# A change to a kernel

A Trainium2 kernel in raw Bass. Each change is traced through the code before it is run; then its result is given, and at the end why.

## The inputs

From the reference program:

~~~python
D_MODEL = 1024
BATCH = 1
SEQ = 256
DEPTH = 2
GDN_HEADS = 8
GDN_DK = 128
GDN_DV = 128
GDN_QK = GDN_HEADS * GDN_DK
GDN_WIDTH = GDN_HEADS * GDN_DV
GDN_CONV_CH = 2 * GDN_QK + GDN_WIDTH
CONV_WIDTH = 5
CHUNK = 64
DIFF_HEADS = 8
DIFF_DH = 64
DIFF_DV = 2 * DIFF_DH
DIFF_QK = DIFF_HEADS * 2 * DIFF_DH
DIFF_WIDTH = DIFF_HEADS * DIFF_DV
Q_BLOCK = 128
ROPE_THETA = 500000.0
ROPE_DIM = DIFF_DH // 4
EPS = 1e-6
_SEG = (GDN_QK, GDN_QK, GDN_WIDTH, 4 * GDN_HEADS, GDN_WIDTH,
        DIFF_QK, DIFF_QK, DIFF_WIDTH, DIFF_WIDTH, D_MODEL, D_MODEL)
N_IN = sum(_SEG)
SPLIT_IDX = tuple(sum(_SEG[:i + 1]) for i in range(len(_SEG) - 1))
DEPTH_2 = 1
MIX_WIDTH = D_MODEL
POOL_WIDTH = MIX_WIDTH // 2
POOL_WINDOWS = (2, 4, 8, 16)
N_POOL_GROUPS = len(POOL_WINDOWS)
POOL_GROUP_DIM = POOL_WIDTH // N_POOL_GROUPS
ATTN_WIDTH = MIX_WIDTH - POOL_WIDTH
HEAD_DIM = 64
N_ATTN_HEADS = ATTN_WIDTH // HEAD_DIM
DILATED_BRANCHES = ((128, 1), (512, 4), (2048, 16))
ATTN_BLOCK = 128
def setup_inputs(seed=0):
    out = dict(first_inputs(seed))
    for name, value in second_inputs(seed + 1).items():
        if name != "x":
            out[name + "_2"] = value
    return out
def setup_inputs(seed=0):
    import zlib
    import numpy as np
    out = dict(_drawn_inputs(seed))
    spreads = {}
    factors = {'diff_subln_w': 3.834,
     'b_router_2': 2.678,
     'b_gate_up_2': 8.0,
     'b_down_2': 8.0,
     'g_ple_2': 7.592}
    for name, (base, spread) in spreads.items():
        noise = np.random.default_rng([zlib.crc32(name.encode()), seed]).standard_normal(out[name].shape)
        drawn = base * np.exp(spread * noise) if base else spread * noise
        out[name] = __import__('jax').numpy.asarray(drawn.astype(out[name].dtype))
    for name, factor in factors.items():
        out[name] = (out[name] * factor).astype(out[name].dtype)
    return out
~~~

## The kernel

This version passes the check below. Parts that the changes do not touch are left out, as marked.

~~~python
import math
from contextlib import ExitStack
import numpy as np
import concourse.bass as bass
from concourse import mybir
F32 = mybir.dt.float32
I32 = mybir.dt.int32
ALU = mybir.AluOpType
ACT = mybir.ActivationFunctionType
AXX = mybir.AxisListType.X
P = 128
S = 256
NT = S // P
D = 1024
KC = D // P
DEPTH = 2
H = 8
PAIRS = 4
NB = 512
CH = 3 * D
CB = CH // P
TAPS = 5
PAD = TAPS // 2
AB = 3 * D
# ... lines 25 to 28 left out
BASE = 16
# ... lines 30 to 38 left out
ROPE_HALF = 8
NEG = -1e30
DIFF_SCALE = 64 ** -0.5
C_ID, C_TRI, C_STRICT, C_IOTA, C_LVL = 0, 128, 384, 512, 640
# ... lines 43 to 45 left out
C_MISC = C_ID16 + BASE
C_N = C_MISC + 12
V_NORM, V_MIX, V_FFN, V_PLE, V_FIN, V_POOL, V_N = 0, 16, 24, 32, 40, 48, 52
V_BANK = (0, 0, 1)
GATE_BANKS = ((4, 6), (5, 7))
def shape_constants():
    j = np.arange(P)[:, None]
    i = np.arange(P)[None, :]
    c = np.zeros((P, C_N), np.float32)
    c[:, C_ID:C_ID + P] = j == i
    c[:, C_TRI:C_TRI + P] = j <= i
    c[:, C_TRI + P:C_TRI + 2 * P] = j >= i
# ... lines 58 to 69 left out
    inv = np.float64(500000.0) ** (-(np.arange(0, 2 * ROPE_HALF, 2) / (2.0 * ROPE_HALF)))
    c[:, C_MISC:C_MISC + ROPE_HALF] = inv.astype(np.float32)
    for l in range(DEPTH):
        lam = 0.8 - 0.6 * math.exp(-0.3 * l)
# ... lines 74 to 85 left out
    for m in range(512):
# ... lines 87 to 90 left out
        b = dist if dist < 16 else min(31, 16 + int(math.log(dist / 16) / math.log(2048 / 16) * 16))
        oh[b, m] = 1.0
    return {"c_main": c, "c_band": band.reshape(S, 4 * S), "c_count": count.astype(np.float32), "c_bucket": oh}
def block_kernel(nc, a, out):
    ctx = ExitStack()
    with ctx:
        def sb(name, shape, dt=F32):
            return ctx.enter_context(nc.sbuf_tensor(name, shape, dt))
        sems = {}
        def s(name):
            if name not in sems:
                sems[name] = ctx.enter_context(nc.semaphore(name))
# ... lines 103 to 110 stand in the diff
        def await_once(eng, signal):
            for name, signals in ONCE.items():
                if signal in signals:
                    eng.wait_ge(s(name), signals.index(signal) + 1)
        class Steps:
            def __init__(self, eng, name):
                self.eng, self.sem, self.base, self.n = eng, s(name), 0, 0
            def start(self, base):
                self.base, self.n = base, 0
            def do(self, ins):
                self.n += 1
                ins.then_inc(self.sem, 1)
            def fence(self, but=0):
                self.eng.wait_ge(self.sem, self.base + self.n - but)
            def link(self, ins):
                self.do(ins)
                self.fence()
            def ended(self, n):
                assert self.n == n, (self.n, n)
# ... lines 130 to 141 left out
        c_main = sb("c_main_sb", [P, C_N])
        ident = c_main[:, C_ID:C_ID + P]
        tri = c_main[:, C_TRI:C_TRI + 2 * P].rearrange("p (d j) -> p d j", d=2)
        strict = c_main[:, C_STRICT:C_STRICT + P]
        iota = c_main[:, C_IOTA:C_IOTA + P]
        lvl = c_main[:, C_LVL:C_M16].rearrange("p (n d j) -> p n d j", n=TOP, d=2)
        m16 = c_main[:, C_M16:C_BLK].rearrange("p (d j) -> p d j", d=2)
        m_base = c_main[:, C_BLK:C_ID16]
        id16 = c_main[:, C_ID16:C_MISC]
        inv_freq = c_main[:, C_MISC:C_MISC + 8]
        lam_init = c_main[:, C_MISC + 8:C_MISC + 10]
        one_lam = c_main[:, C_MISC + 10:C_MISC + 12]
        ones = sb("ones", [P, P])
        vec = sb("vec", [P, V_N])
        conv_wT = sb("conv_wT", [P, DEPTH * TAPS * CB])
# ... lines 157 to 161 left out
        lam_s, neg_lam = small[:, 28:32], small[:, 32:34]
        st_d, rs_d = small[:, 34:36], small[:, 36:38]
        cosb = sb("cosb", [P, NT, ROPE_HALF])
        sinb = sb("sinb", [P, NT, ROPE_HALF])
        wab = sb("wab", [P, DEPTH * KC * 4 * H])
# ... lines 167 to 172 left out
        R_GDN, R_SUB, R_ALOG, R_DT, R_LAM, R_N = 0, 128, 256, 272, 288, 544
        rows = sb("rows", [P, DEPTH * R_N])
        rounds_i = sb("rounds_i", [P, 1], I32)
        rel = sb("rel", [33, H])
        pos_i = sb("pos_i", [P, NT], I32)
        scratch = nc.dram_tensor("bias_scratch", (H, P, NB), F32).ap()
# ... lines 179 to 192 left out
        def wk(n, k=1):
            return view(W0 + int(n * NB), int(k * NB))
# ... lines 195 to 222 left out
        bucket = wk(13)[0:33, :]
# ... lines 224 to 266 left out
        gatesT = view(8672, 256)
# ... lines 268 to 281 left out
        for pos in range(26):
            slot = pos % LAYER_SLOTS
# ... lines 284 to 287 left out
        LOADED = [DEPTH * n + 1 for n in PER_LAYER]
        def tile_src(l, pos):
            if pos < 6:
                c = pos * NB
            elif pos < 12:
                c = Q_B + (pos - 6) * NB
            elif pos < 16:
                c = (Z_A if pos < 14 else Z_B) + (pos % 2) * NB
            elif pos < 24:
                g, kind = divmod(pos - 16, 4)
# ... lines 298 to 300 left out
            else:
                return a["w_out"][l, :, (pos - 24) * NB:(pos - 23) * NB]
            return a["w_in"][l, :, c:c + NB]
        def tile_read(l, pos):
            if pos < 6:
                return "qkv_ps", l * 12 + 2 * (pos + 1)
            if pos < 12:
                return "seg_ps", l * 12 + 2 * (pos - 5)
            if pos < 16:
                return "z_ps", l * 8 + 2 * (pos - 11)
            if pos < 24:
# ... lines 312 to 342 stand in the diff
                load(dst, src, f"w_in_slot{slot}")
                read[slot] = reader
            for l in range(DEPTH):
# ... lines 346 to 351 stand in the diff
                        sp.wait_ge(s("rows_stored"), 16 * (l + 1))
                        for rows_of, dst, name in ((0, E_all, "g_rows_in"), (4 * H, LT_all, "b_rows_in")):
                            load(dst.rearrange("p h u c -> p (h u c)"),
                                 rows_scratch[rows_of:rows_of + 4 * H, :].rearrange("(o r) c -> o (r c)", o=1).broadcast_to([P, 4 * H * P]), name)
                    if l == 0 and pos == 6:
                        sp.wait_ge(s("bias_rows"), H)
                        for h0, h1 in ((0, 5), (5, H)):
                            load(scratch[h0:h1].rearrange("h p n -> p h n"),
                                 wk(bias_at[h0], h1 - h0).rearrange("p (h n) -> p h n", n=NB), "bias_stored")
            sp.wait_ge(s("z_gated"), 8 * DEPTH)
            load(grow_l, a["final_norm_w"].rearrange("(o n) -> o n", o=1).broadcast_to([P, D]), "fnorm_in")
            for n in range(4):
                load_tile(slot_w(MIX_SLOTS[n]), a["w_in_2"][0, :, n * NB:(n + 1) * NB].rearrange(lay, p=P), MIX_SLOTS[n],
                          ("z2_ps", 2 * (n + 1)))
            read[5] = ("x_added", 4 * DEPTH)
            for n in range(2):
                load_tile(slot_w(MIX_SLOTS[4 + n]), a["w_out_2"][0, :, n * NB:(n + 1) * NB].rearrange(lay, p=P),
                          MIX_SLOTS[4 + n], ("xm_ps", n + 3))
            sp.wait_ge(s("x_added"), 4 * DEPTH)
            load(band, a["c_band"].rearrange("(t p) (g c) -> p t g c", p=P, g=4), "mix_in")
            load(count.rearrange("p (t c) -> p t c", t=NT), a["c_count"].rearrange("(t p) c -> p t c", p=P), "mix_in")
            load(wpool, a["w_pool_2"][0].rearrange("g p c -> p g c"), "mix_in")
            sp.wait_ge(s("bias_stored"), 32)
            sp.wait_ge(s("x_final"), NT)
            for t in range(NT):
                src = bass.AP(scratch.tensor, 255 - t * P, [[NB - 1, P], [P * NB, H], [1, S]])
                load(bias2.rearrange("p (h t k) -> p h t k", h=H, t=NT)[:, :, t, :], src, "mix_in")
            def bias_rows_in(row):
                for g in range(2):
                    load(bpad[32 * g:32 * g + 1, :], row[:, g * D:(g + 1) * D], "bias_in")
            def expert(e, i, slots=range(6)):
                for j in slots:
                    if i is None and j in read:
                        sp.wait_ge(s(read[j][0]), read[j][1])
                    if j < 4:
                        src = gate_up_src[ds(e * D + j * 256, 256), :].rearrange("(p k) n -> p (k n)", k=2)
                    else:
                        src = down_src[ds(e * D + (j - 4) * 512, 512), :].rearrange("(p k) n -> p (k n)", k=4)
                    if i is not None:
                        sp.wait_ge(s({3: "gate_up_ps", 5: "y_ps"}.get(j, f"w_used{j}")), i)
                    load(slot_mem(j), src, f"w_in_slot{j}")
# ... lines 393 to 398 left out
            await_once(sp, "pooled")
            load(grow, a["g_ffn_2"].broadcast_to([P, D]), "g_ffn_in")
            sp.wait_ge(s("x_mixed"), 4)
            load(wr, a["w_router_2"][0].rearrange("(k p) e -> p k e", p=P), "ffn_in")
            load(brow, a["b_router_2"].broadcast_to([P, NE]), "ffn_in")
            load(b_down[0:NE, :], a["b_down_2"][0], "ffn_in")
            expert(0, None, (0, 5))
            load(ptok, a["p_2"][0, 0].rearrange("(t p) c -> p t c", p=P), "ple_in")
            load(grow_l, a["g_final_2"].rearrange("(o n) -> o n", o=1).broadcast_to([P, D]), "ple_in")
# ... lines 408 to 414 left out
            for n in range(2):
                sp.wait_ge(s(f"w_used{n}"), n_items)
                load(slot_w(n), a["w_ple_gate_2"][0, :, n * NB:(n + 1) * NB].rearrange(lay, p=P), f"w_in_slot{n}")
            sp.wait_ge(s("w_used2"), n_items)
            load(slot_mem(2)[:, 0:2048].rearrange("p (k n) -> p k n", k=2), a["w_ple_proj_2"][0].rearrange(lay, p=P), "w_in_slot2")
            for t in range(NT):
                sp.wait_ge(s("y_final"), t + 1)
                load(out[0][t * P:(t + 1) * P, :], x[:, t, :], "stored")
            sp.wait_ge(s("stored"), 16 * NT)
        @block.tensor
        def _(pe):
            def w_wait(l, pos):
                slot, k = LAYER_TILES[pos]
                pe.wait_ge(s(f"w_in_slot{slot}"), 16 * (l * PER_LAYER[slot] + k + 1))
                return slot_w(slot)
            def transpose16(src, n, ready=None, bank=0):
                for t in range(NT):
                    if ready:
                        pe.wait_ge(s(ready[0]), ready[1] + t * ready[2])
                    for kp in range(4):
                        for kk in range(2):
                            last = pe.transpose(pb[bank + kp][:, (2 * kk + t) * P:(2 * kk + t + 1) * P], src(t, 2 * kp + kk), ident)
                        if t == NT - 1:
                            last.then_inc(s("tr_ps"), 1)
                pe.wait_ge(s("tr_act"), 2 * (n + 1))
                pe.wait_ge(s("tr_dve"), 2 * (n + 1))
            def product(dst, lhs, w, n_k=KC):
                for k in range(n_k):
                    mm = pe.matmul(dst, lhs(k), w(k), start=(k == 0), stop=(k == n_k - 1))
# ... lines 444 to 460 stand in the diff
                mm.then_inc(s("ab_ps"), 1)
                for u in range(12):
                    if u % 2 == 0:
                        w = w_wait(l, u // 2)
# ... lines 465 to 469 left out
                    mm.then_inc(s("qkv_ps"), 1)
                    if u == 0:
                        pe.wait_ge(s("rr_in"), NT * (l + 1))
                        for t in range(NT):
# ... lines 474 to 480 stand in the diff
                            pe.matmul(pb[(4, 7)[h % 2]][:, :], rel[:, h:h + 1].broadcast_to([33, P]), bucket,
# ... lines 482 to 487 stand in the diff
                            mm = pe.matmul(pb[5][:, 32 + d * 16:32 + (d + 1) * 16], ones[:, :], g_d, start=True, stop=True)
                        mm.then_inc(s("gcum_ps"), 1)
                    elif u == 3:
# ... lines 491 to 670 left out
                for g in range(2):
# ... lines 672 to 676 left out
                    for kind in range(2):
                        w = w_wait(l, 18 + 4 * g + kind)
                        src = (yaT, ybT)[kind]
# ... lines 680 to 704 left out
            mm.then_inc(once("pool_ps"), 1)
            await_once(pe, "pooled")
# ... lines 707 to 709 left out
            mm.then_inc(once("pmix_ps"), 1)
            await_once(pe, "pmixed")
# ... lines 712 to 744 left out
            pe.wait_ge(s("at_y"), DEPTH * H + PAIRS)
# ... lines 746 to 749 left out
            mm.then_inc(once("boutT_ps"), 1)
            await_once(pe, "boutT")
# ... lines 752 to 760 left out
            mm.then_inc(once("logits_ps"), 1)
            await_once(pe, "mask_sb")
# ... lines 763 to 766 left out
            pe.matmul(pb[1][:, 2 * NE:3 * NE], ones[:, :], msk[:, 1, :], start=False, stop=True).then_inc(once("rank_ps"), 1)
            await_once(pe, "gates_sb")
            for t in range(NT):
                mm = pe.transpose(pb[2][0:NE, t * P:(t + 1) * P], gates[:, t, :], ident)
            mm.then_inc(once("gatesT_ps"), 1)
            await_once(pe, "gatesT")
# ... lines 773 to 847 left out
            mm.then_inc(once("pT_ps"), 1)
            await_once(pe, "pT_sb")
            transpose16(blk(x), 10, ("x_moe", 2, 2))
# ... lines 851 to 860 left out
        def _(act):
            me = Steps(act, "act_steps")
            in_layer = Steps(act, "act_layer_steps")
            in_head = Steps(act, "act_head_steps")
            in_merge = Steps(act, "act_merge_steps")
            def copies16(n, scale, bank=0):
                for j, kp in enumerate((0, 2)):
                    act.wait_ge(s("tr_ps"), 4 * n + kp + 1)
                    for kk in range(2):
                        k = 2 * kp + kk
                        dst, sc = scale(k)
                        last = act.activation(dst, pb[bank + kp][:, kk * S:(kk + 1) * S], ACT.Copy, scale=sc)
# ... lines 873 to 878 left out
                steps.fence()
                ss_rstd(steps)
            def ss_rstd(steps):
                steps.link(act.activation(rstd, ss, ACT.Ln, bias=eps, scale=1.0 / D))
# ... lines 883 to 903 stand in the diff
                in_layer.fence()
                ss_rstd(in_layer)
                act.wait_ge(s("ab_ps"), l + 1)
                act.wait_ge(s("rstd"), l + 1)
                for t in range(NT):
# ... lines 909 to 920 stand in the diff
                        act.wait_ge(s("silu_sb"), l * 12 + u - 1)
                    act.activation(sgm[u % 2], conv_o[u % 2], ACT.Sigmoid).then_inc(s("sgm_sb"), 1)
                def unit_squares(i):
                    act.wait_ge(s("silu_sb"), l * 12 + NORM_UNITS[i] + 1)
# ... lines 925 to 927 left out
                def unit_rnorms(i):
# ... lines 929 to 933 left out
                    act.activation(qk_rn[i % 2], qk_rn[i % 2], ACT.Exp, scale=-0.5).then_inc(s("qk_rn"), 1)
                def decay_exp(n):
                    act.wait_ge(s("gd_diff"), hb + n + 1)
                    act.activation(E_all[:, n], E_all[:, n], ACT.Exp).then_inc(s("gd_ex"), 1)
                for u in range(12):
                    if l == 0 and u in (7, 8):
                        for h in range(4 * (u - 7), 4 * (u - 6)):
                            act.wait_ge(s("bias_ps"), h + 1)
                            act.activation(wk(bias_at[h]), pb[(4, 7)[h % 2]][:, :], ACT.Copy).then_inc(s("bias_rows"), 1)
# ... lines 943 to 947 left out
                act.preload_act_table_set("natural_log_exp_and_others")
                act.wait_ge(s("gcum_cp"), l + 1)
                act.activation(eg[:, :], gcum[:, :], ACT.Exp)
                act.activation(gend[:, :], gend[:, :], ACT.Exp).then_inc(s("gcum_sb"), 1)
                for n in range(4):
                    decay_exp(n)
                for u in range(12):
                    act.wait_ge(s("seg_ps"), l * 12 + u + 1)
                    dst = (qb, kb, vb)[u // 4]
                    act.activation(dst[:, u % 2, (u // 2 % 2) * NB:(u // 2 % 2 + 1) * NB], pb[u % 4][:, :], ACT.Copy,
# ... lines 958 to 983 left out
                def chunk_rstd(n):
# ... lines 985 to 989 left out
                    act.activation(rs_o, rs_o, ACT.Exp, scale=-0.5).then_inc(s("gd_rs"), 1)
# ... lines 991 to 995 left out
                def attention_rstd(n):
                    act.wait_ge(s("at_ss"), hb + n + 1)
                    in_head.link(act.activation(rs_d, st_d, ACT.Ln, bias=eps, scale=1.0 / P))
                    act.activation(rs_d, rs_d, ACT.Exp, scale=-0.5).then_inc(s("at_rs"), 1)
# ... lines 1000 to 1016 left out
                def z_last():
                    in_head.fence()
                    act.activation(mz, mz, ACT.Exp, scale=-1.0).then_inc(s("z_exp"), 1)
# ... lines 1020 to 1069 left out
                for t in range(NT):
                    act.wait_ge(s("x_added"), 4 * l + 2 * (t + 1))
                    square_sum(t)
            me.start(0)
            await_once(act, "mix_gain")
# ... lines 1075 to 1089 left out
            await_once(act, "pool_ps")
            act.activation(pooledT[:, 0:NB], pb[0][:, :], ACT.Copy)
            act.activation(pooledT[:, NB:2 * NB], pb[1][:, :], ACT.Copy).then_inc(once("pooled"), 1)
            await_once(act, "pmix_ps")
# ... lines 1094 to 1096 left out
            last.then_inc(once("pmixed"), 1)
            def pair_qk(i):
                act.wait_ge(s("at_qkT_ps"), DEPTH * H + i + 1)
                if i > 0:
                    act.wait_ge(s("at_s_ps"), 2 * (DEPTH * H + i))
# ... lines 1102 to 1118 left out
            await_once(act, "boutT_ps")
            act.activation(mixT[:, 4:6, :], pb[0][:, :].rearrange("p (k t) -> p k t", k=2), ACT.Copy)
            act.activation(mixT[:, 6:8, :], pb[1][:, :].rearrange("p (k t) -> p k t", k=2), ACT.Copy).then_inc(once("boutT"), 1)
            copies16(9, lambda k: (hT[:, k, :], vec[:, V_FFN + k:V_FFN + k + 1]))
            row_rstd(me, h2, "x_mixed")
            await_once(act, "top_neg")
            for t in range(NT):
                last = act.activation(gates[:, t, :], logits[:, t, :], ACT.Exp, bias=rt[:, t:t + 1])
            last.then_inc(once("gate_exp"), 1)
            await_once(act, "gatesT_ps")
            act.activation(gatesT[0:NE, :], pb[2][0:NE, 0:2 * P], ACT.Copy).then_inc(once("gatesT"), 1)
# ... lines 1130 to 1135 left out
            act.preload_act_table_set("sigmoid_and_others")
# ... lines 1137 to 1148 left out
            act.preload_act_table_set("natural_log_exp_and_others")
            await_once(act, "pT_ps")
            act.activation(pT, pb[3][:, :].rearrange("p (k t) -> p k t", k=2), ACT.Copy).then_inc(once("pT_sb"), 1)
            copies16(10, lambda k: (hT[:, k, :], vec[:, V_PLE + k:V_PLE + k + 1]))
            row_rstd(me, xn3, "x_moe")
            def last_rstd(t):
                act.wait_ge(s("x_ple"), 2 * (t + 1))
                me.link(act.activation(xn3[:, t, :], x[:, t, :], ACT.Square, accum_out=ss[:, t:t + 1]))
                me.link(act.activation(rstd[:, t:t + 1], ss[:, t:t + 1], ACT.Ln, bias=eps, scale=1.0 / D))
                act.activation(rstd[:, t:t + 1], rstd[:, t:t + 1], ACT.Exp, scale=-0.5).then_inc(s("rstd"), 1)
            for u in range(4):
                act.wait_ge(s("ple_low"), u + 1)
                me.link(act.activation(pl[u], pl[u], ACT.Exp, scale=-1.0))
                me.link(act.activation(pl[u], pl[u], ACT.Ln, bias=one1))
                act.activation(pl[u], pl[u], ACT.Exp, scale=-1.0).then_inc(s("ple_exp"), 1)
# ... lines 1164 to 1167 left out
        def _(dve):
            me = Steps(dve, "dve_steps")
            in_layer = Steps(dve, "dve_layer_steps")
            in_conv = Steps(dve, "dve_conv_steps")
            in_diff = Steps(dve, "dve_diff_steps")
            in_dil = Steps(dve, "dve_dil_steps")
            in_moe = Steps(dve, "dve_moe_steps")
            def copies16(n, scale, bank=0):
                for kp in (1, 3):
                    dve.wait_ge(s("tr_ps"), 4 * n + kp + 1)
                    for kk in range(2):
                        dst, sc = scale(2 * kp + kk)
                        src = pb[bank + kp][:, kk * S:(kk + 1) * S]
                        last = dve.tensor_copy(dst, src) if sc is None else dve.tensor_scalar(dst, src, sc, None, ALU.mult)
                    last.then_inc(s("tr_dve"), 1)
            def normed(dst, n, row, signal):
                dve.wait_ge(s("rstd"), n)
                for t in range(NT):
                    dve.scalar_tensor_tensor(dst[:, t, :], x[:, t, :], rstd[:, t:t + 1], row, ALU.mult, ALU.mult).then_inc(s(signal), 1)
            me.do(dve.memset(small[:, :], EPS))
            me.do(dve.memset(ones[:, :], 1.0))
# ... lines 1189 to 1228 stand in the diff
                hb = l * H
                copies16(4 * l, lambda k: (hT[:, k, :], vec[:, l * KC + V_NORM + k:l * KC + V_NORM + k + 1]), 4)
                dve.wait_ge(s("rstd"), l + 1)
                for t in range(NT):
                    dve.tensor_scalar(rr_in[:, t, :], ones[:, :], rstd[:, t:t + 1], None, ALU.mult).then_inc(s("rr_in"), 1)
# ... lines 1234 to 1239 stand in the diff
                in_layer.do(dve.tensor_scalar(ab_t[:, 0], z, 0.0, None, ALU.max))
                in_layer.link(dve.tensor_scalar(ab_t[:, 2], z, -1.0, None, ALU.mult))
                dve.tensor_tensor(ab_t[:, 1], z, ab_t[:, 2], ALU.min).then_inc(s("ab_neg"), 1)
                dve.wait_ge(s("ab_exp"), l + 1)
                in_layer.do(dve.tensor_scalar(ab[:, 0:2], ab[:, 0:2], 1.0, None, ALU.add))
                in_layer.link(dve.tensor_tensor(ab_t[:, 0], ab_t[:, 0], ab_t[:, 1], ALU.add))
# ... lines 1246 to 1251 stand in the diff
                                      rr.unsqueeze(1).broadcast_to([P, 2, S]), ALU.mult).then_inc(s("qkv_sb"), 1)
                def conv_unit(u):
                    dve.wait_ge(s("qkv_sb"), l * 12 + u + 1)
                    if u >= 2:
                        dve.wait_ge(s("silu_sb"), l * 12 + u - 1)
                    for j in range(TAPS):
                        for m in range(2):
                            b = 2 * u + m
                            src, dst = conv_b[:, b, j:j + S], conv_o[u % 2][:, m * S:(m + 1) * S]
                            c = l * (TAPS * CB) + j * CB + b
                            w = conv_wT[:, c:c + 1]
                            if j == 0:
                                in_conv.do(dve.tensor_scalar(dst, src, w, None, ALU.mult))
                                continue
                            in_conv.fence(1)
                            ins = dve.scalar_tensor_tensor(dst, src, w, dst, ALU.mult, ALU.add)
                            if j == TAPS - 1 and m == 1:
# ... lines 1269 to 1278 left out
                for u in range(12):
# ... lines 1280 to 1284 left out
                    if u == 2:
                        dve.wait_ge(s("gcum_ps"), l + 1)
                        in_layer.link(dve.tensor_copy(gcum[:, :], pb[5][:, 0:32]))
                        dve.tensor_tensor(gend[:, :], pb[5][:, 32:64], gcum[:, :], ALU.subtract).then_inc(s("gcum_cp"), 1)
# ... lines 1289 to 1295 left out
                def rotate(t4):
                    v4 = t4.rearrange("p t (g c) -> p t g c", g=16)
                    x1, x2 = v4[:, :, :, 0:ROPE_HALF], v4[:, :, :, ROPE_HALF:2 * ROPE_HALF]
                    for t in range(NT):
                        cs = cosb[:, t:t + 1, :].broadcast_to([P, 16, ROPE_HALF])
                        sn = sinb[:, t:t + 1, :].broadcast_to([P, 16, ROPE_HALF])
# ... lines 1302 to 1305 left out
                        in_layer.do(dve.tensor_tensor(x1[:, t], rp[0][:, t], rp[1][:, t], ALU.subtract))
                        ins = dve.tensor_tensor(x2[:, t], rp[2][:, t], rp[3][:, t], ALU.add)
# ... lines 1308 to 1323 left out
                def gram_decay(n):
# ... lines 1325 to 1330 left out
                    dve.tensor_tensor(E4, E4, kk4[:, 1:2].broadcast_to([P, 2, NT, P]), ALU.mult).then_inc(s("gd_kkd"), 1)
# ... lines 1332 to 1338 left out
                def invert_base(n0, n1):
                    a, b = 2 * n0, 2 * n1
                    in_layer.link(dve.tensor_copy(Uc[:, :, a:b, :], id16.unsqueeze(1).unsqueeze(1).broadcast_to([P, 2, b - a, BASE])))
                    def row_copies(i):
                        w = BASE - 1 - i
                        for d in range(2):
                            row, lo = (i, i + 1) if d == 0 else (BASE - 1 - i, 0)
# ... lines 1346 to 1406 left out
                def beta_kv(n):
                    kv = units(pb[4][:, :])
                    dve.wait_ge(s("gd_kv_ps"), hb + n + 1)
                    dve.tensor_tensor(vbeta.rearrange("p (d t) c -> p d t c", d=2),
                                      kv.rearrange("p (s t) c -> p s t c", s=2)[:, 1:2].broadcast_to([P, 2, NT, P]),
                                      ab[:, 0:2, :, n:n + 1].broadcast_to([P, 2, NT, P]), ALU.mult).then_inc(s("gd_vb"), 1)
# ... lines 1413 to 1453 left out
                def chunk_vnew(n):
                    dve.wait_ge(s("gd_ws_ps"), hb + n + 1)
                    dve.tensor_tensor(us[:, 1:3, :], us[:, 1:3, :], units(pb[7][:, 0:2 * P]), ALU.subtract).then_inc(s("gd_vnew"), 1)
# ... lines 1457 to 1528 left out
                def gate_merge(g, t):
# ... lines 1530 to 1534 left out
                    dve.tensor_tensor(qb[:, t, g * NB:(g + 1) * NB], mg[2 * t], mg[2 * t + 1], ALU.add).then_inc(s("merged"), 1)
# ... lines 1536 to 1546 left out
                for u in range(4):
                    dve.wait_ge(s("xo_ps"), 4 * l + u + 1)
                    xs = x[:, u // 2, (u % 2) * NB:(u % 2 + 1) * NB]
                    dve.tensor_tensor(xs, xs, pb[u][:, :], ALU.add).then_inc(s("x_added"), 1)
                dve.wait_ge(s("x_added"), 4 * (l + 1))
            dve.wait_ge(s("fnorm_in"), 16)
            await_once(dve, "mix_gain")
# ... lines 1554 to 1590 left out
            for u in range(4):
                dve.wait_ge(s("xm_ps"), u + 1)
                xs = x[:, u // 2, (u % 2) * NB:(u % 2 + 1) * NB]
                dve.tensor_tensor(xs, xs, pb[4 + u][:, :], ALU.add).then_inc(s("x_mixed"), 1)
# ... lines 1595 to 1599 left out
            r2 = Steps(dve, "dve_router_steps")
            await_once(dve, "logits_ps")
            dve.wait_ge(s("rstd"), DEPTH + 2)
# ... lines 1603 to 1608 left out
            dve.tensor_scalar(rt[:, 0:2].unsqueeze(2), top8[:, :, 0:1], -1.0, None, ALU.mult).then_inc(once("top_neg"), 1)
# ... lines 1610 to 1612 left out
            r2.fence()
            r2.link(dve.tensor_reduce(rt[:, 2:4], m_gt, AXX, ALU.add))
            r2.link(dve.tensor_scalar(rt[:, 4:6], rt[:, 2:4], -1.0, float(TOPK), ALU.mult, ALU.add))
            src, dst = m_eq, pre0
            for sh in (1, 2, 4, 8, 16):
                r2.do(dve.tensor_copy(dst[:, :, 0:sh], src[:, :, 0:sh]))
                r2.link(dve.tensor_tensor(dst[:, :, sh:NE], src[:, :, sh:NE], src[:, :, 0:NE - sh], ALU.add))
                src, dst = dst, (pre1 if dst is pre0 else pre0)
            for t in range(NT):
                r2.do(dve.scalar_tensor_tensor(msk[:, t, :], src[:, t, :], rt[:, 4 + t:5 + t], m_eq[:, t, :], ALU.is_le, ALU.mult))
            r2.fence()
            dve.tensor_tensor(msk, msk, m_gt, ALU.add).then_inc(once("mask_sb"), 1)
            normed(h2, DEPTH + 2, grow, "h2_sb")
            dve.wait_ge(s("h2_sb"), NT)
            dve.memset(ysb, 0.0).then_inc(s("y_sb"), 1)
            await_once(dve, "mask_sb")
            await_once(dve, "gate_exp")
            r2.link(dve.tensor_tensor(gates, gates, msk, ALU.mult))
            r2.link(dve.tensor_reduce(rt[:, 6:8], gates, AXX, ALU.add))
            r2.link(dve.reciprocal(rt[:, 8:10], rt[:, 6:8]))
            for t in range(NT):
                ins = dve.tensor_scalar(gates[:, t, :], gates[:, t, :], rt[:, 8 + t:9 + t], None, ALU.mult)
            ins.then_inc(once("gates_sb"), 1)
            await_once(dve, "rank_ps")
            r2.link(dve.scalar_tensor_tensor(ranks, pb[1][:, 0:2 * NE].rearrange("p (t e) -> p t e", t=NT), 1.0, msk, ALU.add, ALU.mult))
            await_once(dve, "gates_sb")
            for r in range(ROUNDS + 1):
                r2.do(dve.tensor_scalar(rkx[:, :, r * NE:(r + 1) * NE], ranks, -1.0 - CAP * r, None, ALU.add))
                r2.do(dve.tensor_copy(gx[:, :, r * NE:(r + 1) * NE], gates))
            r2.link(dve.tensor_reduce(rt[:, 10:11], pb[1][:, 2 * NE:3 * NE], AXX, ALU.max))
            r2.link(dve.tensor_scalar(rt[:, 11:12], rt[:, 10:11], float(CAP), 1.0, ALU.is_gt, ALU.add))
            for r in range(2, ROUNDS):
                r2.link(dve.scalar_tensor_tensor(rt[:, 11:12], rt[:, 10:11], float(CAP * r), rt[:, 11:12], ALU.is_gt, ALU.add))
# ... lines 1646 to 1653 left out
            with dve.Fori(0, n_items) as i:
# ... lines 1655 to 1666 left out
                in_moe.link(dve.scalar_tensor_tensor(uc, uc, 1.0, gm, ALU.add, ALU.mult))
# ... lines 1668 to 1673 left out
                in_moe.ended(2)
            dve.wait_ge(s("combined"), n_items + 1)
            for u in range(4):
                xs = x[:, u // 2, (u % 2) * NB:(u % 2 + 1) * NB]
# ... lines 1678 to 1684 stand in the diff
                dve.tensor_scalar(pl[u], pb[t + 2 * (u % 2)][:, :], rstd[:, t:t + 1], -40.0, ALU.mult, ALU.max).then_inc(s("ple_low"), 1)
            def last_norm(t):
                dve.wait_ge(s("x_ple"), 2 * (t + 1))
                dve.wait_ge(s("rstd"), DEPTH + 4 + t)
                dve.scalar_tensor_tensor(x[:, t, :], x[:, t, :], rstd[:, t:t + 1], grow_l, ALU.mult, ALU.mult).then_inc(s("y_final"), 1)
            dve.wait_ge(s("ple_in"), 16 * 2)
            dve.wait_ge(s("rstd"), DEPTH + 3)
            gate_low(0)
            for u in range(4):
# ... lines 1694 to 1698 left out
                r3.link(dve.tensor_tensor(pl[u], pl[u], pb[4 + t + 2 * g][:, :], ALU.mult))
                xs = x[:, t, g * NB:(g + 1) * NB]
                dve.tensor_tensor(xs, xs, pl[u], ALU.add).then_inc(s("x_ple"), 1)
                if u == 2:
                    last_norm(0)
# ... lines 1704 to 1709 stand in the diff
                for n in range(H):
                    E4 = E_all[:, n].rearrange("p (d t) c -> p d t c", d=2)
                    pool.wait_ge(s("gd_ex"), hb + n + 1)
                    pool.tensor_tensor(E4, E4, tri.unsqueeze(2).broadcast_to([P, 2, NT, P]), ALU.mult).then_inc(s("gd_em"), 1)
# ... lines 1714 to 1716 left out
                for n in range(H):
                    pool.wait_ge(s("gd_kkd"), hb + n + 1)
                    for q in range(TOP):
                        if hb + n > 0:
                            pool.wait_ge(s("gd_v_ps"), (hb + n - 1) * TOP + q + 1)
                        pool.tensor_tensor(Lv[q].rearrange("p (d t) c -> p d t c", d=2),
                                           LT_all[:, n].rearrange("p (d t) c -> p d t c", d=2),
                                           lvl[:, q].unsqueeze(2).broadcast_to([P, 2, NT, P]), ALU.mult).then_inc(s("gd_lvl"), 1)
            pool.wait_ge(s("at_y"), DEPTH * H)
_INS = ["x", "positions", "norm_w", "w_in", "conv_w", "a_log", "dt_bias", "gdn_norm_w", "diff_lambda", "diff_subln_w",
        "w_pa", "w_pb", "w_out", "final_norm_w", "p_2", "g_mix_2", "w_in_2", "w_pool_2", "pool_scale_2", "rel_bias_2",
# ... lines 1728 to 1741 left out
~~~

## The check

Each version is built for the chip and then run in the instruction-level simulator with its race detector on. The run must end, and the outputs must be finite and agree with the reference within bounds. A version can fail by a data race, a semaphore race, a deadlock, NaN or inf, wrong values, a read of memory that it has not written, or a refusal by the build. The simulator fills memory that was never written with NaN and refuses most reads of bytes that still belong to an earlier tile.

## Change 1, to the kernel above

~~~diff
--- before.py
+++ after.py
@@ -103,8 +103,8 @@
             return sems[name]
         ONCE = {
             "pe_once": ("vec_ps", "pool_ps", "pmix_ps", "boutT_ps", "logits_ps", "rank_ps", "gatesT_ps", "pT_ps"),
-            "act_once": ("sincos", "vec_sb", "lam_exp", "pooled", "pmixed", "boutT", "gate_exp", "gatesT", "pT_sb"),
-            "dve_once": ("ones_set", "angles", "lam_sums", "mix_gain", "top_neg", "mask_sb", "gates_sb"),
+            "act_once": ("vec_sb", "lam_exp", "sincos", "pooled", "pmixed", "boutT", "gate_exp", "gatesT", "pT_sb"),
+            "dve_once": ("ones_set", "mix_gain", "lam_sums", "angles", "top_neg", "mask_sb", "gates_sb"),
         }
         def once(signal):
             return next(s(name) for name, signals in ONCE.items() if signal in signals)
@@ -312,31 +312,24 @@
                 return "merge_ps1", l * 8 + pos - 15
             return "xo_ps", l * 4 + pos - 21
         lay = "(k p) n -> p k n"
-        NCONST = 8 + DEPTH * 7 + 2
         @block.sync
         def _(sp):
             def load(dst, src, name, **kw):
                 sp.dma_start(dst, src, **kw).then_inc(s(name), 16)
-            load(c_main[:, :], a["c_main"], "const_in")
-            load(x[:, :, :], a["x"][0].rearrange("(t p) c -> p t c", p=P), "const_in")
-            load(wk(0)[V_NORM:V_MIX, 0:P], a["norm_w"].rearrange("l (k p) -> (l k) p", p=P), "const_in")
+            load(c_main[:, C_ID:C_TRI], a["c_main"][:, C_ID:C_TRI], "vec_in")
+            for t in range(NT):
+                load(x[:, t, :], a["x"][0, t * P:(t + 1) * P, :], "x_in")
+            load(wk(0)[V_NORM:V_MIX, 0:P], a["norm_w"].rearrange("l (k p) -> (l k) p", p=P), "vec_in")
             for row, name in ((V_MIX, "g_mix_2"), (V_FFN, "g_ffn_2"), (V_PLE, "g_ple_2"), (V_FIN, "final_norm_w")):
                 src = a[name] if name != "final_norm_w" else a[name].rearrange("(l n) -> l n", l=1)
-                load(wk(0)[row:row + 8, 0:P], src.rearrange("l (k p) -> (l k) p", p=P), "const_in")
-            load(wk(0)[V_POOL:V_N, 0:P], a["pool_scale_2"].rearrange("l (k p) -> (l k) p", p=P), "const_in")
+                load(wk(0)[row:row + 8, 0:P], src.rearrange("l (k p) -> (l k) p", p=P), "vec_in")
+            load(wk(0)[V_POOL:V_N, 0:P], a["pool_scale_2"].rearrange("l (k p) -> (l k) p", p=P), "vec_in")
             for l in range(DEPTH):
-                load(wk(0)[0:TAPS * CB, (1 + l) * P:(2 + l) * P], a["conv_w"][l].rearrange("w (b p) -> (w b) p", p=P), "const_in")
+                load(wk(0)[0:TAPS * CB, (1 + l) * P:(2 + l) * P], a["conv_w"][l].rearrange("w (b p) -> (w b) p", p=P), "vec_in")
+            for l in range(DEPTH):
                 load(wab[:, l * 256:(l + 1) * 256].rearrange("p (k n) -> p k n", k=KC),
-                     a["w_in"][l, :, AB:AB + 4 * H].rearrange(lay, p=P), "const_in")
-                for off, n, src in ((R_GDN, P, a["gdn_norm_w"][l:l + 1, :]), (R_SUB, P, a["diff_subln_w"][l:l + 1, :]),
-                                    (R_ALOG, 16, a["a_log"][l:l + 1].rearrange("o d h -> o (d h)")),
-                                    (R_DT, 16, a["dt_bias"][l:l + 1].rearrange("o d h -> o (d h)")),
-                                    (R_LAM, 256, a["diff_lambda"][l:l + 1].rearrange("o d h -> o (d h)"))):
-                    load(rows[:, l * R_N + off:l * R_N + off + n], src.broadcast_to([P, n]), "const_in")
-            load(rel[0:32, :], a["rel_bias_2"], "const_in")
-            load(pos_i[:, :], a["positions"][0].rearrange("(t p) -> p t", p=P), "const_in", allow_slow_non_contiguous=True)
+                     a["w_in"][l, :, AB:AB + 4 * H].rearrange(lay, p=P), "wab_in")
             read = {}
-            load(bucket, a["c_bucket"], "bucket_in")
             def load_tile(dst, src, slot, reader):
                 if slot in read:
                     sp.wait_ge(s(read[slot][0]), read[slot][1])
@@ -346,6 +339,11 @@
                 for pos in range(26):
                     slot = LAYER_TILES[pos][0]
                     load_tile(slot_w(slot), tile_src(l, pos).rearrange(lay, p=P), slot, tile_read(l, pos))
+                    if l == 0 and pos == 0:
+                        load(c_main[:, C_TRI:C_N], a["c_main"][:, C_TRI:C_N], "const_in")
+                        load(pos_i[:, :], a["positions"][0].rearrange("(t p) -> p t", p=P), "const_in", allow_slow_non_contiguous=True)
+                        load(rel[0:32, :], a["rel_bias_2"], "const_in")
+                        load(bucket, a["c_bucket"], "const_in")
                     if pos == 4:
                         sp.wait_ge(s("gpT_sb"), l + 1)
                         load(rows_scratch, gpT, "rows_stored")
@@ -444,17 +442,19 @@
                 return mm
             def blk(ap):
                 return lambda t, k: ap[:, t, k * P:(k + 1) * P]
-            pe.wait_ge(s("const_in"), 16 * NCONST)
             await_once(pe, "ones_set")
+            pe.wait_ge(s("vec_in"), 16 * (7 + DEPTH))
             pe.transpose(pb[0][:, 0:V_N], wk(0)[0:V_N, 0:P], ident[0:V_N, 0:V_N])
             for l in range(DEPTH):
                 last = pe.transpose(pb[1][:, l * P:l * P + TAPS * CB], wk(0)[0:TAPS * CB, (1 + l) * P:(2 + l) * P],
                                     ident[0:TAPS * CB, 0:TAPS * CB])
             last.then_inc(once("vec_ps"), 1)
-            await_once(pe, "vec_sb")
             for l in range(DEPTH):
                 hb = l * H
-                transpose16(blk(x), 4 * l, ("x_added", 4 * l - 2, 2) if l > 0 else None, 4)
+                transpose16(blk(x), 4 * l, ("x_added", 4 * l - 2, 2) if l > 0 else ("x_in", 16, 16), 4)
+                if l == 0:
+                    await_once(pe, "vec_sb")
+                    pe.wait_ge(s("wab_in"), 16 * DEPTH)
                 for t in range(NT):
                     mm = product(pb[6][:, t * 32:(t + 1) * 32], lambda k: hT[:, k, t * P:(t + 1) * P],
                                  lambda k: wab[:, l * 256 + k * 32:l * 256 + (k + 1) * 32])
@@ -474,7 +474,7 @@
                             mm = pe.matmul(pb[4][:, t * P:(t + 1) * P], rr_in[:, t, :], ident, start=True, stop=True)
                         mm.then_inc(s("rr_ps"), 1)
                     elif l == 0 and u in (6, 7):
-                        pe.wait_ge(s("bucket_in"), 16)
+                        pe.wait_ge(s("const_in"), 16 * 4)
                         for h in range(4 * (u - 6), 4 * (u - 5)):
                             if h >= 2:
                                 pe.wait_ge(s("bias_rows"), h - 1)
@@ -482,6 +482,8 @@
                                       start=True, stop=True).then_inc(s("bias_ps"), 1)
                     if u == 1:
                         pe.wait_ge(s("g_sb"), l + 1)
+                        if l == 0:
+                            pe.wait_ge(s("const_in"), 16 * 4)
                         for d in range(2):
                             g_d = ab[:, 2 + d, :, :].rearrange("p t h -> p (t h)")
                             pe.matmul(pb[5][:, d * 16:(d + 1) * 16], tri[:, d, :], g_d, start=True, stop=True)
@@ -883,21 +885,18 @@
                 act.activation(rstd, rstd, ACT.Exp, scale=-0.5).then_inc(s("rstd"), 1)
             def hT_with(at):
                 return lambda k: (hT[:, k, :], vec[:, at(k)])
-            await_once(act, "angles")
-            act.activation(cosb[:, :, :], cosb[:, :, :], ACT.Sin)
-            act.activation(sinb[:, :, :], sinb[:, :, :], ACT.Sin).then_inc(once("sincos"), 1)
+            act.preload_act_table_set("natural_log_exp_and_others")
             await_once(act, "vec_ps")
             act.activation(vec[:, :], pb[0][:, 0:V_N], ACT.Copy)
             act.activation(conv_wT[:, 0:TAPS * CB], pb[1][:, 0:TAPS * CB], ACT.Copy)
             act.activation(conv_wT[:, TAPS * CB:2 * TAPS * CB], pb[1][:, P:P + TAPS * CB], ACT.Copy).then_inc(once("vec_sb"), 1)
-            await_once(act, "lam_sums")
-            act.activation(lam_s, lam_s, ACT.Exp).then_inc(once("lam_exp"), 1)
             await_once(act, "vec_sb")
-            act.preload_act_table_set("natural_log_exp_and_others")
             def square_sum(t):
                 in_layer.do(act.activation(kb[:, t, :], x[:, t, :], ACT.Square, accum_out=ss[:, t:t + 1]))
             for t in range(NT):
+                act.wait_ge(s("x_in"), 16 * (t + 1))
                 square_sum(t)
+            await_once(act, "ones_set")
             for l in range(DEPTH):
                 hb = l * H
                 copies16(4 * l, lambda k: (hT[:, k, :], vec[:, l * KC + V_NORM + k:l * KC + V_NORM + k + 1]), 4)
@@ -909,12 +908,20 @@
                     last = act.activation(ab[:, :, t, :], pb[6][:, t * 32:(t + 1) * 32].rearrange("p (c h) -> p c h", c=4),
                                           ACT.Copy, scale=rstd[:, t:t + 1])
                 last.then_inc(s("ab_sb"), 1)
+                if l == 0:
+                    act.wait_ge(s("rows_in"), 16 * 5 * DEPTH)
                 act.wait_ge(s("ab_neg"), l + 1)
                 in_layer.link(act.activation(ab_t[:, 1], ab_t[:, 1], ACT.Exp))
                 in_layer.do(act.activation(ab_t[:, 1], ab_t[:, 1], ACT.Ln, bias=one1))
                 in_layer.do(act.activation(ab[:, 0:2], ab[:, 0:2], ACT.Exp, scale=-1.0))
                 act.activation(ea[:, :, :], rows[:, l * R_N + R_ALOG:l * R_N + R_ALOG + 16].rearrange("p (d h) -> p d h", d=2),
                                ACT.Exp).then_inc(s("ab_exp"), 1)
+                if l == 0:
+                    await_once(act, "lam_sums")
+                    act.activation(lam_s, lam_s, ACT.Exp).then_inc(once("lam_exp"), 1)
+                    await_once(act, "angles")
+                    act.activation(cosb[:, :, :], cosb[:, :, :], ACT.Sin)
+                    act.activation(sinb[:, :, :], sinb[:, :, :], ACT.Sin).then_inc(once("sincos"), 1)
                 def sigmoid_unit(u):
                     act.wait_ge(s("conv_sb"), l * 12 + u + 1)
                     if u >= 2:
@@ -1189,40 +1196,43 @@
             me.do(dve.memset(rel[32:33, :], 1.0))
             me.fence()
             me.link(dve.memset(one1, 1.0))
-            dve.wait_ge(s("const_in"), 16 * NCONST)
-            me.link(dve.tensor_copy(cosb[:, :, 0:1], pos_i[:, :].unsqueeze(2)))
             dve.tensor_scalar(ones[:, 0:1], ones[:, 0:1], 1.0, None, ALU.mult).then_inc(once("ones_set"), 1)
-            ang, turn = wk(5)[:, 0:16].rearrange("p (t c) -> p t c", t=NT), wk(5)[:, 16:32].rearrange("p (t c) -> p t c", t=NT)
-            me.link(dve.tensor_tensor(ang, cosb[:, :, 0:1].broadcast_to([P, NT, ROPE_HALF]),
-                                      inv_freq.unsqueeze(1).broadcast_to([P, NT, ROPE_HALF]), ALU.mult))
-            MAGIC = 1.5 * 2.0 ** 23
-            TWO_PI = (6.28125, 0.00193500518798828125, 2 * math.pi - 6.28125 - 0.00193500518798828125)
-            for dst, quarter in ((sinb, 0.0), (cosb, 0.25)):
-                me.link(dve.tensor_scalar(turn, ang, 1.0 / (2 * math.pi), quarter, ALU.mult, ALU.add))
-                me.link(dve.tensor_scalar(turn, turn, MAGIC, None, ALU.add))
-                me.link(dve.tensor_scalar(turn, turn, MAGIC, None, ALU.subtract))
-                me.link(dve.scalar_tensor_tensor(dst[:, :, :], turn, -TWO_PI[0], ang, ALU.mult, ALU.add))
-                me.link(dve.scalar_tensor_tensor(dst[:, :, :], turn, -TWO_PI[1], dst[:, :, :], ALU.mult, ALU.add))
-                me.link(dve.scalar_tensor_tensor(dst[:, :, :], turn, -TWO_PI[2], dst[:, :, :], ALU.mult, ALU.add))
-                if quarter:
-                    me.link(dve.tensor_scalar(dst[:, :, :], dst[:, :, :], math.pi / 2, None, ALU.add))
-                me.link(dve.tensor_scalar(dst[:, :, :], dst[:, :, :], 3.141592, -3.141592, ALU.min, ALU.max))
-            dve.tensor_scalar(sinb[:, :, :], sinb[:, :, :], 1.0, None, ALU.mult).then_inc(once("angles"), 1)
-            lam_p = wk(6)
-            for l in range(DEPTH):
-                lp = rows[:, l * R_N + R_LAM:l * R_N + R_LAM + 256].rearrange("p (a b c) -> p a b c", a=2, b=2)
-                me.link(dve.tensor_tensor(lam_p[:, 0:128].rearrange("p (a c) -> p a c", a=2), lp[:, :, 0, :], lp[:, :, 1, :], ALU.mult))
-                me.link(dve.tensor_reduce(lam_s[:, 2 * l:2 * l + 2], lam_p[:, 0:128].rearrange("p (a c) -> p a c", a=2), AXX, ALU.add))
-                sub = rows[:, l * R_N + R_SUB:l * R_N + R_SUB + P]
-                me.link(dve.tensor_scalar(sub, sub, one_lam[:, l:l + 1], None, ALU.mult))
-            dve.tensor_scalar(lam_s, lam_s, 1.0, None, ALU.mult).then_inc(once("lam_sums"), 1)
-            await_once(dve, "lam_exp")
-            lam2 = lam_s.rearrange("p (l a) -> p l a", a=2)
-            me.link(dve.tensor_tensor(neg_lam.unsqueeze(2), lam2[:, :, 1:2], lam2[:, :, 0:1], ALU.subtract))
-            me.link(dve.tensor_tensor(neg_lam, neg_lam, lam_init, ALU.subtract))
-            await_once(dve, "sincos")
+            await_once(dve, "ones_set")
             await_once(dve, "vec_sb")
             dve.tensor_tensor(vec[:, V_MIX:V_MIX + KC], vec[:, V_MIX:V_MIX + KC], vec[:, V_FIN:V_FIN + KC], ALU.mult).then_inc(once("mix_gain"), 1)
+            def angle_rows():
+                me.link(dve.tensor_copy(cosb[:, :, 0:1], pos_i[:, :].unsqueeze(2)))
+                ang, turn = wk(5)[:, 0:16].rearrange("p (t c) -> p t c", t=NT), wk(5)[:, 16:32].rearrange("p (t c) -> p t c", t=NT)
+                me.link(dve.tensor_tensor(ang, cosb[:, :, 0:1].broadcast_to([P, NT, ROPE_HALF]),
+                                          inv_freq.unsqueeze(1).broadcast_to([P, NT, ROPE_HALF]), ALU.mult))
+                MAGIC = 1.5 * 2.0 ** 23
+                TWO_PI = (6.28125, 0.00193500518798828125, 2 * math.pi - 6.28125 - 0.00193500518798828125)
+                for dst, quarter in ((sinb, 0.0), (cosb, 0.25)):
+                    me.link(dve.tensor_scalar(turn, ang, 1.0 / (2 * math.pi), quarter, ALU.mult, ALU.add))
+                    me.link(dve.tensor_scalar(turn, turn, MAGIC, None, ALU.add))
+                    me.link(dve.tensor_scalar(turn, turn, MAGIC, None, ALU.subtract))
+                    me.link(dve.scalar_tensor_tensor(dst[:, :, :], turn, -TWO_PI[0], ang, ALU.mult, ALU.add))
+                    me.link(dve.scalar_tensor_tensor(dst[:, :, :], turn, -TWO_PI[1], dst[:, :, :], ALU.mult, ALU.add))
+                    me.link(dve.scalar_tensor_tensor(dst[:, :, :], turn, -TWO_PI[2], dst[:, :, :], ALU.mult, ALU.add))
+                    if quarter:
+                        me.link(dve.tensor_scalar(dst[:, :, :], dst[:, :, :], math.pi / 2, None, ALU.add))
+                    me.link(dve.tensor_scalar(dst[:, :, :], dst[:, :, :], 3.141592, -3.141592, ALU.min, ALU.max))
+                dve.tensor_scalar(sinb[:, :, :], sinb[:, :, :], 1.0, None, ALU.mult).then_inc(once("angles"), 1)
+            def lambda_sums():
+                dve.wait_ge(s("const_in"), 16 * 4)
+                lam_p = wk(6)
+                for l in range(DEPTH):
+                    lp = rows[:, l * R_N + R_LAM:l * R_N + R_LAM + 256].rearrange("p (a b c) -> p a b c", a=2, b=2)
+                    me.link(dve.tensor_tensor(lam_p[:, 0:128].rearrange("p (a c) -> p a c", a=2), lp[:, :, 0, :], lp[:, :, 1, :], ALU.mult))
+                    me.link(dve.tensor_reduce(lam_s[:, 2 * l:2 * l + 2], lam_p[:, 0:128].rearrange("p (a c) -> p a c", a=2), AXX, ALU.add))
+                    sub = rows[:, l * R_N + R_SUB:l * R_N + R_SUB + P]
+                    me.link(dve.tensor_scalar(sub, sub, one_lam[:, l:l + 1], None, ALU.mult))
+                dve.tensor_scalar(lam_s, lam_s, 1.0, None, ALU.mult).then_inc(once("lam_sums"), 1)
+            def lambda_ends():
+                await_once(dve, "lam_exp")
+                lam2 = lam_s.rearrange("p (l a) -> p l a", a=2)
+                me.link(dve.tensor_tensor(neg_lam.unsqueeze(2), lam2[:, :, 1:2], lam2[:, :, 0:1], ALU.subtract))
+                me.link(dve.tensor_tensor(neg_lam, neg_lam, lam_init, ALU.subtract))
             me.link(dve.memset(conv_b[:, :, 0:PAD], 0.0))
             me.link(dve.memset(conv_b[:, :, PAD + S:XC], 0.0))
             for l in range(DEPTH):
@@ -1234,6 +1244,8 @@
                 in_layer.do(dve.memset(conv_b[:, 0:H, 0:PAD], 0.0))
                 in_layer.do(dve.memset(conv_b[:, 0:H, PAD + S:XC], 0.0))
                 dve.wait_ge(s("ab_sb"), l + 1)
+                if l == 0:
+                    dve.wait_ge(s("rows_in"), 16 * 5 * DEPTH)
                 z = ab[:, 2:4]
                 dt_row = rows[:, l * R_N + R_DT:l * R_N + R_DT + 16].rearrange("p (d h) -> p d h", d=2).unsqueeze(2).broadcast_to([P, 2, NT, H])
                 in_layer.link(dve.tensor_tensor(z, z, dt_row, ALU.add))
@@ -1246,6 +1258,11 @@
                 in_layer.do(dve.reciprocal(ab[:, 0:2], ab[:, 0:2]))
                 in_layer.link(dve.tensor_scalar(ab_t[:, 0], ab_t[:, 0], -1.0, None, ALU.mult))
                 dve.tensor_tensor(z, ab_t[:, 0], ea[:, :, :].unsqueeze(2).broadcast_to([P, 2, NT, H]), ALU.mult).then_inc(s("g_sb"), 1)
+                if l == 0:
+                    lambda_sums()
+                    angle_rows()
+                    lambda_ends()
+                    await_once(dve, "sincos")
                 def scale_unit(u):
                     dve.wait_ge(s("qkv_ps"), l * 12 + u + 1)
                     dve.tensor_tensor(qkv_unit(u), pb[u % 4][:, :].rearrange("p (b c) -> p b c", b=2),
@@ -1678,7 +1695,7 @@
                 dve.tensor_tensor(xs, xs, pb[4 + u][:, :], ALU.add).then_inc(s("x_moe"), 1)
             dve.wait_ge(s("x_moe"), 4)
             copies16(10, lambda k: (hT[:, k, :], vec[:, V_PLE + k:V_PLE + k + 1]))
-            r3 = Steps(dve, "dve_ple_steps")
+            r3 = r2
             def gate_low(u):
                 dve.wait_ge(s("ple_ps"), 2 * u + 1)
                 t = u // 2
@@ -1704,6 +1721,12 @@
             last_norm(1)
         @block.gpsimd
         def _(pool):
+            for l in range(DEPTH):
+                for off, n, src in ((R_ALOG, 16, a["a_log"][l:l + 1].rearrange("o d h -> o (d h)")),
+                                    (R_DT, 16, a["dt_bias"][l:l + 1].rearrange("o d h -> o (d h)")),
+                                    (R_LAM, 256, a["diff_lambda"][l:l + 1].rearrange("o d h -> o (d h)")),
+                                    (R_GDN, P, a["gdn_norm_w"][l:l + 1, :]), (R_SUB, P, a["diff_subln_w"][l:l + 1, :])):
+                    pool.dma_start(rows[:, l * R_N + off:l * R_N + off + n], src.broadcast_to([P, n])).then_inc(s("rows_in"), 16)
             for l in range(DEPTH):
                 hb = l * H
                 pool.wait_ge(s("b_rows_in"), 16 * (l + 1))
~~~

### Trace

1. Hunks in order.
- `ONCE`: reorders `act_once` (vec_sb, lam_exp, sincos) and `dve_once` (ones_set, mix_gain, lam_sums, angles).
- SP preamble: `const_in` is split into `vec_in`, `x_in` and `wab_in`. x is loaded as two DMAs. The row loads leave SP.
- SP layer loop: after tile 0, four `const_in` loads (c_main rest, pos_i, rel, bucket).
- PE: waits on `vec_in`, `x_in`, `wab_in` and `const_in`; `vec_sb` is awaited after the first transposes.
- ACT: sin/cos and lambda work moves into layer 0; x squares wait on `x_in`; `rows_in` wait added.
- DVE: the same work moves after `g_sb`, with scratch `wk(5)` and `wk(6)`.
- `r3 = r2`.
- Pool: ten DMAs into `rows`, signalling `rows_in`.

2. `ONCE` order. ACT increments `vec_sb` first (value 1). In layer 0 it increments `lam_exp` (2), then `sincos` (3). DVE increments `ones_set` (1), `mix_gain` (2), `lam_sums` (3) in `lambda_sums()` and `angles` (4) in `angle_rows()`. The lists agree with program order, and the later names keep positions 5 to 7 on DVE and 4 on for ACT. No wait is off by one.

3. DMA totals.
- `vec_in`: c_main identity 1, norm_w 1, four gain vectors, pool_scale 1, conv_w 2. That is 9, and PE waits `16 * (7 + DEPTH)` = 144.
- `wab_in`: 2 DMAs, wait 32.
- `const_in`: 4 DMAs, wait 64.
- `rows_in`: 5 × 2 = 10 DMAs, wait 160.

Each of these waits takes the full total of its semaphore, so every DMA behind it has landed.

4. `x_in` is different. SP runs `for t in range(NT): load(x[:, t, :], ..., "x_in")` with no wait between the trips. DMA 0 fills x[:, 0, :] and DMA 1 fills x[:, 1, :]; both add 16 to one semaphore, final value 32. Which waits read it? PE's `transpose16(..., ("x_in", 16, 16), 4)` waits for 16 at t=0 and 32 at t=1. ACT waits `16 * (t + 1)`, again 16 and then 32.

5. Can the value 16 be reached without DMA 0 being complete? The Trainium skill page on DMA says a DMA runs on up to 16 engines that finish independently, each adding one. It says that with two DMAs in flight on one semaphore, a wait for the first's count can pass on early completions of the second. Example: 12 engine increments from t=0 and 4 from t=1 give 16, while four engines of t=0 still owe their partitions. Both tiles are [128, 1024], so k = 16 for each.

6. Does another wait close it? PE waits `vec_in` 144 before the x transposes. Those nine DMAs use other buffers and another semaphore. One `vec_in` load precedes x and eight follow it on SP. By the same skill page, completion is not FIFO per issuing engine, and only the full 16, not a partial count, means that all data has landed. The sow rule could carry some ordering for an engine that later posts a `vec_in` increment, but smaller vector loads use fewer engines: norm_w has 16 rows, pool_scale 4, the gains 8 and conv_w 120 (k = 15 at most on HWDGE). They do not cover all engines after both x loads. ACT waits `vec_ps`, which inherits only PE's knowledge. The wait at 16 is therefore met by different increments and stays open.

7. Is this a pattern of the printed code elsewhere? `w_in_slot` loads are separated by reader waits; `ple_in` is awaited as `16 * 2`; `bias_stored` is awaited at 32; the row broadcasts use the two names `g_rows_in` and `b_rows_in`. The old x load had its one total, `NCONST`. The partial wait is new.

8. PSUM banks. PE writes pb[0] and pb[1] for vectors, then the x transposes use banks 4 to 7. ACT reads pb[0] and pb[1] meanwhile, which are different banks. PE reaches `await_once(pe, "vec_sb")` before qkv unit 0 rewrites pb[0]. pb[6] is rewritten after the `tr_act` and `tr_dve` waits. This closes.

9. ACT initialisation. `square_sum` writes `ss`, which lies in `small`, memset by DVE. ACT has awaited `vec_ps`; PE reached it past `ones_set`, which follows `me.fence()` and the linked `one1` memset. The added `await_once(act, "ones_set")` also orders eps and one1 directly. Reads are initialised.

10. Late constants. Tri on PE: `const_in` 64 is awaited at u=1, before the `tri[:, d, :]` matmul. rel and bucket: the wait stands at u=6. DVE waits `rows_in` before `dt_row` and `const_in` before `one_lam`, pos_i and inv_freq. ACT waits `rows_in` before R_ALOG. Pool's tri follows `gd_ex`, ACT work that itself comes after the `angles` wait. All closed.

11. Deadlock. ACT gives `ab_exp`; DVE then gives `g_sb` and `lam_sums`; ACT takes the exp and waits `angles`; DVE computes angles before waiting `lam_exp` and `sincos`. No circle. PE stops, among others, for `g_sb` and `qkv_sb`, both of which follow.

12. Scratch. `wk(5)` columns 0 to 31 and `wk(6)` columns 0 to 127 are now written after the `conv_b` pad memsets, and only blocks 0:H are cleared again per layer. Whether these views overlap `conv_b`, hT or rr_in rests on left-out lines, so it stays undecided.

13. `r3 = r2`: same engine, counter carried on, and the Fori uses `in_moe`. Fences use base + n over all r2 increments, so the value is consistent. Two semaphores fewer and four more; the total cannot be formed here.

14. Weighing. The counts, once-signals, banks and cycles hold. The open point is step 5: a wait for 16 on `x_in` with two unordered DMAs in flight. It comes at the very start, before any scratch overlap could matter. The forecast is that the detector reports that semaphore wait first. The remaining doubt is whether the simulator treats the two loads on one queue as ordered.

Verdict before the run: it fails with a semaphore race (chance of passing: 35 in 100).

### Result

The version passed the check.

## Why change 1 passed

A near version failed with a data race:

~~~text
RaceCondition: Single-core race (core 0)
READ(c_main_sb) without proper synchronization with prior op WRITE(c_main_sb) that updates const_in to 16, but this READ only waited on const_in >= 0. The prior op is SDMA packets on HWDGE queue of SP (qSPDynamicHW) engines 0,1,2,3,4,5,6,7,8,9,10,11,12,13,14,15 (#14 on engine 0).
Prior Instruction I-66 :  SP DMACopy out=[dt.float32@c_main_sb_set+128:[[1820, 128], [1, 1692]]] in=[dt.float32@c_main_dram_set+128:[[1820, 128], [1, 1692]]] queue=qSPDynamicHW mode=Copy oob_is_err=True cce_op=AluOpType.bypass single_packet=False ant_dge_precooked=True  update:S[const_in]+=16
[cut]
~~~

From that version to this one:

~~~diff
--- before.py
+++ after.py
@@ -1202,5 +1202,4 @@
             dve.tensor_tensor(vec[:, V_MIX:V_MIX + KC], vec[:, V_MIX:V_MIX + KC], vec[:, V_FIN:V_FIN + KC], ALU.mult).then_inc(once("mix_gain"), 1)
             def angle_rows():
-                dve.wait_ge(s("const_in"), 16 * 4)
                 me.link(dve.tensor_copy(cosb[:, :, 0:1], pos_i[:, :].unsqueeze(2)))
                 ang, turn = wk(5)[:, 0:16].rearrange("p (t c) -> p t c", t=NT), wk(5)[:, 16:32].rearrange("p (t c) -> p t c", t=NT)
@@ -1221,4 +1220,5 @@
                 dve.tensor_scalar(sinb[:, :, :], sinb[:, :, :], 1.0, None, ALU.mult).then_inc(once("angles"), 1)
             def lambda_sums():
+                dve.wait_ge(s("const_in"), 16 * 4)
                 lam_p = wk(6)
                 for l in range(DEPTH):
~~~

The place easiest to break is the late load of `c_main[:, C_TRI:C_N]`, now issued after tile 0. At `l == 0` DVE calls `lambda_sums()` first, then `angle_rows()`. The first reads `one_lam`, the second `pos_i` and `inv_freq`. The line `dve.wait_ge(s("const_in"), 16 * 4)` at the head of `lambda_sums()` precedes all three reads, and 64 is the full total of the four `const_in` loads.

In the near version this wait stood inside `angle_rows()`, the second call. The message reports a read of `c_main_sb` that "only waited on const_in >= 0" against I-66, the load from column 128 on. The part of it shown does not name the reading instruction; likely it is the `one_lam` scaling of `sub`. The deciding rule is in the message: the read needs proper synchronization with the load, here by a wait on the load's semaphore.

For `x_in`, the Trainium skill's DMA page supplies a closure. PE waits for all 144 of `vec_in` before transposing x. The `norm_w` load follows both x loads and has 16 rows, so likely k = 16. Each engine's increment is strongly ordered behind that engine's earlier writes, both x tiles included. ACT inherits this through `vec_ps`. The run does not show which rule the checker used.

On a chip. No chip run of this version is shown, and a pass in the simulator leaves that open.

The trace in hindsight. Step 6 went wrong: "smaller vector loads use fewer engines: norm_w has 16 rows". Sixteen rows give k = 16 by the page's divisor rule, and the load is issued after both x loads. The strongly ordered increments, which the step itself raised, then cover all sixteen engines once `vec_in` reaches 144. The gains (8 rows), `pool_scale_2` (4) and `conv_w` (120, k = 15) indeed do not, but one full-width load is enough. `V_NORM, V_MIX` = 0, 16 and the order of the SP lines showed this before the run.

Steps 4, 5 and 7 are right that a wait for 16 on `x_in` alone would be weak with two loads in flight. Step 14 ranked it as the failure on the strength of step 6. The passing version has that wait, covered as above.

Step 10 reached the right finding on `const_in` but never quoted the call order `lambda_sums()`, `angle_rows()`, on which it depends. Step 12 left the scratch overlap undecided; the check reported nothing there.

To carry over. When one preload wait is split and its readers move into helper functions, check that each wait sits in the helper called first. Before faulting a partial wait on a shared DMA semaphore, work out k for every later load from the same queue that the reader has fully awaited.
